# A change to a kernel

A Trainium2 kernel in Tile. Each change is traced through the code before it is run; then its result is given, and at the end why.

## The inputs

From the reference program:

~~~python
D_MODEL = 1024
BATCH = 1
SEQ = 512
DEPTH = 2
GRID_W = 64
CTX_LEN = 256
EPS = 1e-6
NA_HEADS = 8
NA_HEAD_DIM = 64
NA_WIDTH = NA_HEADS * NA_HEAD_DIM
NA_WIN_R = 8
NA_WIN_C = 16
NA_QBLOCK_C = 16
NA_KBAND_C = NA_QBLOCK_C + NA_WIN_C
POOL_WINDOWS = (2, 4, 8, 16)
POOL_GROUP = 128
POOL_WIDTH = POOL_GROUP * len(POOL_WINDOWS)
MLA_HEADS = 8
MLA_NOPE = 64
MLA_ROPE = 32
MLA_V = 64
MLA_Q_RANK = 512
MLA_KV_RANK = 256
MLA_QBLOCK = 128
ROPE_BASE = 10000.0
N_BRANCH = 3
BRANCH_W = 512
D_FF = 2816
CONV_W = 3
IN_SIZES = (NA_WIDTH, NA_WIDTH, NA_WIDTH, POOL_WIDTH, MLA_Q_RANK, MLA_KV_RANK, MLA_ROPE, N_BRANCH * D_MODEL)
IN_COLS = 3 * NA_WIDTH + POOL_WIDTH + MLA_Q_RANK + MLA_KV_RANK + MLA_ROPE + N_BRANCH * D_MODEL
kernel_name = 'hybrid_dit_na_pool_mla_block'
_drawn_inputs = setup_inputs
def setup_inputs(seed: int = 0) -> dict:
    key = jax.random.key(seed)
    ks = jax.random.split(key, 24)
    f32 = jnp.float32
    def nrm(k, shape, s):
        return jax.random.normal(k, shape, f32) * s
    def gain(k, n):
        return 1.0 + 0.05 * jax.random.normal(k, (DEPTH, n), f32)
    return {
        'x': nrm(ks[0], (BATCH, SEQ, D_MODEL), 1.0),
        'c': nrm(ks[1], (BATCH, D_MODEL), 1.0),
        'ctx': nrm(ks[2], (BATCH, CTX_LEN, D_MODEL), 1.0),
        'c_ctx': nrm(ks[3], (D_MODEL,), 1.0),
        'w_ada': nrm(ks[4], (DEPTH, D_MODEL, 6 * D_MODEL), 0.5 * D_MODEL ** -0.5),
        'b_ada': nrm(ks[5], (DEPTH, 6 * D_MODEL), 0.02),
        'norm_pre1': gain(ks[6], D_MODEL),
        'norm_post1': gain(ks[7], D_MODEL),
        'norm_pre2': gain(ks[8], D_MODEL),
        'norm_post2': gain(ks[9], D_MODEL),
        'w_in': nrm(ks[10], (DEPTH, D_MODEL, IN_COLS), D_MODEL ** -0.5),
        'na_rpb': nrm(ks[11], (DEPTH, NA_HEADS, 2 * NA_WIN_R - 1, 2 * NA_WIN_C - 1), 0.1),
        'pool_w': nrm(ks[12], (DEPTH, len(POOL_WINDOWS), POOL_GROUP, POOL_GROUP), POOL_GROUP ** -0.5),
        'pool_scale': 1.0 + 0.1 * jax.random.normal(ks[13], (DEPTH, POOL_WIDTH), f32),
        'mla_q_norm': gain(ks[14], MLA_Q_RANK),
        'w_uq': nrm(ks[15], (DEPTH, MLA_Q_RANK, MLA_HEADS * (MLA_NOPE + MLA_ROPE)), MLA_Q_RANK ** -0.5),
        'mla_kv_norm': gain(ks[16], MLA_KV_RANK),
        'w_ukv': nrm(ks[17], (DEPTH, MLA_KV_RANK, MLA_HEADS * (MLA_NOPE + MLA_V)), MLA_KV_RANK ** -0.5),
        'w_branch': nrm(ks[18], (DEPTH, N_BRANCH, BRANCH_W, D_MODEL), BRANCH_W ** -0.5),
        'w_o': nrm(ks[19], (DEPTH, D_MODEL, D_MODEL), D_MODEL ** -0.5),
        'w_up': nrm(ks[20], (DEPTH, D_MODEL, 2 * D_FF), D_MODEL ** -0.5),
        'conv_w': nrm(ks[21], (DEPTH, CONV_W, 2 * D_FF), CONV_W ** -0.5),
        'conv_b': nrm(ks[22], (DEPTH, 2 * D_FF), 0.02),
        'w_down': nrm(ks[23], (DEPTH, D_FF, D_MODEL), D_FF ** -0.5),
    }
def setup_inputs(seed=0):
    import zlib
    import numpy as np
    out = dict(_drawn_inputs(seed))
    spreads = {}
    factors = {'norm_post1': 2.743,
     'norm_post2': 2.789,
     'na_rpb': 8.0,
     'mla_q_norm': 8.0,
     'mla_kv_norm': 8.0,
     'conv_b': 5.55}
    for name, (base, spread) in spreads.items():
        noise = np.random.default_rng([zlib.crc32(name.encode()), seed]).standard_normal(out[name].shape)
        drawn = base * np.exp(spread * noise) if base else spread * noise
        out[name] = jnp.asarray(drawn.astype(out[name].dtype))
    for name, factor in factors.items():
        out[name] = (out[name] * factor).astype(out[name].dtype)
    return out
~~~

## The kernel

This version passes the check below. Parts that the changes do not touch are left out, as marked.

~~~python
import math
from contextlib import ExitStack
import concourse.bass as bass
import concourse.tile as tile
from concourse import mybir
from concourse.masks import make_identity
F32 = mybir.dt.float32
F32R = mybir.dt.float32r
AF = mybir.ActivationFunctionType
ALU = mybir.AluOpType
AX = mybir.AxisListType
PSUM = bass.MemoryType.PSUM
DRAM = bass.MemoryType.DRAM
D = 1024
KD = 8
SX = 512
SC = 256
NL = 2
EPS = 1e-6
FF = 2816
NFT = FF // 128
NEG = -1.0e30
HP = 100
BC = 704
PACE0, PACE1 = 12000.0, 6000.0
POOL_NORM = ()
# ... lines 27 to 33 stand in the diff
NWIN = 47
BIAS_OF_BLOCK = (0, 1, 1, 2)
BAND0 = (0, 8, 24, 32)
class Need:
    def __init__(self, reads=(), takes=(), at=0.0):
        self.reads, self.takes, self.at = reads, takes, at
class Sched:
    HOP = 230.0
    SLACK = 1500.0
    def __init__(self):
        self.t = 0.0
        self.ready, self.last, self.slots, self.slot_of = {}, {}, {}, {}
        self.busy = {}
        self.npool, self.by = 0, {}
        self.back, self.end = None, 0.0
    def pool(self, pool, bufs):
        return _Pool(self, pool, bufs)
    def took(self, key, bufs, name):
        sl = self.slots.setdefault(key, [])
        war = 0.0
        if len(sl) >= bufs:
            old = min(sl, key=lambda x: self.last.get(x, 0.0))
            sl.remove(old)
            war = self.last.get(old, 0.0)
        sl.append(name)
        self.ready[name] = self.last[name] = war
    def free_at(self, key, bufs):
        sl = self.slots.get(key, [])
        return 0.0 if len(sl) < bufs else min(self.last.get(x, 0.0) for x in sl) + self.HOP
    def put(self, eng, start, dur):
        q = self.busy.setdefault(eng, [])
        while len(q) > 40:
            q.pop(0)
        lo = q[0][0] if q else 0.0
        start = max(start, lo)
        for n, (a, b) in enumerate(q):
            if start + dur <= a:
                q.insert(n, (start, start + dur))
                return start + dur
            start = max(start, b)
        q.append((start, start + dur))
        return start + dur
    def op(self, eng, dur, outs, ins, late=0.0):
        t = 0.0
        for x in ins + outs:
            if x in self.ready:
                t = max(t, self.ready[x] + (120.0 if self.by.get(x) == eng else 200.0))
        e = self.end = self.put(eng, t, dur)
        for x in ins + outs:
            if x in self.ready:
                self.last[x] = max(self.last[x], e)
        for x in outs:
            if x in self.ready:
                self.ready[x], self.by[x] = e + late, eng
    def pe(self, dur, out, ins):
        for x in ins:
            if x in self.ready:
                self.t = max(self.t, self.ready[x] + self.HOP)
        if out in self.ready:
            self.t = max(self.t, self.ready[out])
        self.t += dur
        for x in ins + [out]:
            if x in self.ready:
                self.last[x] = max(self.last[x], self.t)
        if out in self.ready:
            self.ready[out], self.by[out] = self.t, "T"
    def when(self, w):
        t = w.at
        for x in w.reads:
            t = max(t, self.ready.get(x.name, 0.0) + self.HOP + self.SLACK)
        for p, tag, bufs in w.takes:
            t = max(t, p.free_at(tag, bufs))
        return t
    def step(self, u):
        w = next(u[3])
        u[2] = w if callable(w) or isinstance(w, Need) else self.t + w
    def run(self, gens):
        live = [[p, n, 0.0, g] for n, (p, g) in enumerate(gens)]
        while live:
            best = None
            for u in live + ([self.back] if self.back else []):
                w = u[2]
                if callable(w):
                    if not w():
                        continue
# ... lines 119 to 142 left out
class _Pool:
    def __init__(self, sch, pool, bufs):
        self.sch, self.pool, self.bufs = sch, pool, bufs
        sch.npool += 1
        self.id = sch.npool
    def tile(self, shape, dt, tag=None, bufs=None, name=None):
        kw = {} if bufs is None else {"bufs": bufs}
        t = self.pool.tile(shape, dt, tag=tag or name, name=name, **kw)
        self.sch.took((self.id, tag or name), bufs or self.bufs, t.name)
        return t
    def free_at(self, tag, bufs):
        return self.sch.free_at((self.id, tag), bufs or self.bufs)
class _Eng:
# ... lines 156 to 158 left out
    def __getattr__(self, op):
        f = getattr(self.eng, op)
        def call(*a, **kw):
            r = f(*a, **kw)
            outs, ins, n, psum, ptr = [], [], 0, False, 0
            for k, v in list(enumerate(a)) + list(kw.items()):
                if hasattr(v, "shape") and hasattr(v, "name"):
                    (outs if k in ("out", "accum_out", 0) else ins).append(v.name)
                    m = 1
                    for d in v.shape[1:]:
# ... lines 169 to 172 left out
            if self.key == "D":
                self.sch.op("D", 4.0 * n * kw["out"].shape[0] / DRATE, outs, ins, 2000.0)
# ... lines 175 to 185 left out
class _NC:
    def __init__(self, sch, nc):
        self.vector = _Eng(sch, "V", nc.vector)
        self.scalar = _Eng(sch, "A", nc.scalar)
        self.gpsimd = _Eng(sch, "P", nc.gpsimd)
        self.sync = _Eng(sch, "D", nc.sync)
        self.tensor = nc.tensor
def body(tc, I, out):
    sch = Sched()
    nc = _NC(sch, tc.nc)
    es = ExitStack()
    def mm(out, lhsT, rhs, start, stop):
        n = 1
        for d in rhs.shape[1:]:
            n *= d
        sch.pe(max(n, 256) * 0.4167 + 2.5 if rhs.dtype == F32R else max(n, 16) * 1.667, out.name, [lhsT.name, rhs.name])
        nc.tensor.matmul(out=out, lhsT=lhsT, rhs=rhs, start=start, stop=stop)
    def tr(out, in_):
        sch.pe(109, out.name, [in_.name])
        nc.tensor.transpose(out=out, in_=in_, identity=ident)
    const = es.enter_context(tc.tile_pool(name="const", bufs=1))
    dram = es.enter_context(tc.tile_pool(name="dram", bufs=1, space=DRAM))
    wp = sch.pool(es.enter_context(tc.tile_pool(name="wp", bufs=1)), 1)
    sm = es.enter_context(tc.tile_pool(name="sm", bufs=8))
    ad = es.enter_context(tc.tile_pool(name="ad", bufs=1))
    psum = {}
    pes = [ExitStack()]
    def psum_pools(name, nmm, n1):
        pes[0].close()
        pes[0] = ExitStack()
        psum["mm"] = sch.pool(pes[0].enter_context(tc.tile_pool(name="mm" + name, bufs=nmm, space=PSUM, reuse_waits="tile")), nmm)
        if n1:
            psum["p1"] = sch.pool(pes[0].enter_context(tc.tile_pool(name="p1" + name, bufs=n1, space=PSUM, reuse_waits="tile")), n1)
    class _P:
        def __init__(self, k):
            self.k = k
        def tile(self, *a, **kw):
            return psum[self.k].tile(*a, **kw)
        def free_at(self, tag, bufs):
            return psum[self.k].free_at(tag, bufs)
    pmm, ps1 = _P("mm"), _P("p1")
    MM, P1 = (pmm, "mm", None), (ps1, "p1", None)
    psum_pools("h", 3, 2)
    man = ExitStack()
    man.enter_context(tc.manual_schedule(engines={mybir.EngineType.PE}))
    ident = const.tile([128, 128], F32, name="ident")
    make_identity(tc.nc, ident)
    ones = const.tile([128, 128], F32, name="ones")
    nc.vector.memset(ones, 1.0)
    sel = const.tile([128, 4], F32, name="sel")
    nc.vector.memset(sel, 0.0)
    nc.vector.memset(sel[:, 0:1], 1.0)
    nc.vector.memset(sel[:, 3:4], 1.0)
    mhalf = const.tile([128, 8], F32, name="mhalf")
    nc.vector.memset(mhalf, -0.5)
    rope_c = const.tile([128, 768], F32, name="rope_c")
    xs = [dram.tile([SX, D], F32, name=f"xs{i}") for i in range(3)]
    cs = [dram.tile([SC, D], F32, name=f"cs{i}") for i in range(2)]
    moda = [dram.tile([2, 6 * D], F32, name=f"moda{i}") for i in range(NL)]
    accd = [dram.tile([8, 128, 768], F32, name=f"accd{i}") for i in range(NL)]
    gated = [dram.tile([8, 128, 768], F32, name=f"gated{i}") for i in range(NL)]
    cnt = {"lo": 0}
    def split(src, n, hi, lo, eng=None, scale=None):
        if scale is not None:
            nc.scalar.activation(out=hi, in_=src, func=AF.Copy, scale=scale)
            nc.vector.scalar_tensor_tensor(out=lo, in0=src, scalar=scale, in1=hi.bitcast(F32),
                                           op0=ALU.mult, op1=ALU.subtract)
            return
        nc.scalar.copy(out=hi, in_=src)
        cnt["lo"] += 1
        e = eng or (nc.gpsimd if cnt["lo"] % 3 == 0 else nc.vector)
        e.tensor_sub(out=lo, in0=src, in1=hi.bitcast(F32))
    class W:
        def __init__(self, src, shape, scale=None):
            self.src, self.shape, self.scale = src, shape, scale
            self.raw = self.w = None
            self.n = 1
            for s_ in shape:
                self.n *= s_
        def dma(self):
# ... lines 266 to 277 stand in the diff
                else:
                    r = lambda t: t[:, :n].rearrange("p (a k c) -> p a k c", a=self.shape[0], k=self.shape[1])
                self.w, self.whi, self.wlo = (r(hi), r(lo)), hi, lo
            return self.w
    def dense(tasks):
        ws = []
        for w, _ in tasks:
            if w is not None and w not in ws:
                ws.append(w)
        pos = {id(w): n for n, w in enumerate(ws)}
        def ahead(n):
            for m in range(n, min(n + 2, len(ws))):
                ws[m].dma()
            if n < len(ws):
                ws[n].prep()
        ahead(0)
        seen = set()
        for w, g in tasks:
            if w is not None:
                w.prep()
                if id(w) not in seen:
                    seen.add(id(w))
                    ahead(pos[id(w)] + 1)
                yield Need([w.whi, w.wlo], [MM])
            yield from g(w.w if w is not None else None)
    def parts(T):
        return [(0, SX), (SX, T)] if T > SX else [(0, T)]
    def mm3(ps, w, mov, nk, T):
        (wh, wl), (mh, ml) = w, mov
        n = 0
        for k in range(nk):
            for ww, mv in ((wh, ml), (wh, mh), (wl, mh)):
                for a, b in parts(T):
                    mm(out=ps[:, a:b], lhsT=ww[:, k, :], rhs=mv[:, k, a:b], start=n == 0, stop=n == 3 * nk - 1)
                n += 1
            if k < nk - 1:
                yield 0
    def evac(ps, hi, lo, scale=None):
        if scale is None:
            nc.scalar.copy(out=hi, in_=ps)
            nc.vector.tensor_sub(out=lo, in0=ps, in1=hi.bitcast(F32))
        else:
            nc.scalar.activation(out=hi, in_=ps, func=AF.Copy if isinstance(scale, float) else AF.Identity, scale=scale)
            nc.vector.scalar_tensor_tensor(out=lo, in0=ps, scalar=scale, in1=hi.bitcast(F32),
                                           op0=ALU.mult, op1=ALU.subtract)
    def rstd_of(ss, ss2=None):
        r = sm.tile([128, 1], F32, tag="rstd", name="rstd")
        nc.gpsimd.tensor_scalar(out=r, in0=ss, scalar1=1.0 if ss2 is None else ss2, scalar2=D * EPS,
                                op0=ALU.mult if ss2 is None else ALU.add, op1=ALU.add)
        nc.gpsimd.tensor_tensor(out=r, in0=r, in1=mhalf[:, 0:1], op=ALU.pow)
        return r
    st = const.tile([128, 8, 2], F32, name="st")
    tch = sm.tile([128, 16], F32, tag="tch", bufs=2, name="tch")
    cin = sm.tile([128, 16], F32, tag="cin", bufs=1, name="cin")
    nc.sync.dma_start(out=cin, in_=I["c2"])
    nc.scalar.activation(out=tch, in_=cin, func=AF.Tanh, scale=0.5)
    nc.vector.scalar_tensor_tensor(out=tch, in0=tch, scalar=1.0, in1=cin, op0=ALU.add, op1=ALU.mult)
    nc.vector.tensor_scalar_mul(out=st.rearrange("p k s -> p (k s)"), in0=tch, scalar1=0.5)
    def ada_end(l, ch, ps, ns):
        sec, half = ch // 2, ch % 2
        gain = {1: "norm_pre1", 2: "norm_post1", 4: "norm_pre2", 5: "norm_post2"}.get(sec)
        cols = slice(ch * 512, (ch + 1) * 512)
        bt = ad.tile([2, 512], F32, tag="adab", bufs=1, name="adab")
        nc.sync.dma_start(out=bt, in_=I["b_ada2"][l, :, cols])
        rt = ad.tile([2, 512], F32, tag="adar", bufs=1, name="adar")
        nc.vector.tensor_add(out=rt, in0=ps[0:2, :], in1=bt)
        if gain is not None:
            gt = ad.tile([2, 512], F32, tag="adag", bufs=1, name="adag")
            nc.sync.dma_start(out=gt, in_=I[gain][l, :, half * 512:(half + 1) * 512])
            nc.gpsimd.tensor_scalar(out=gt, in0=gt, scalar1=32.0, scalar2=None, op0=ALU.mult)
            add = 1.0 if sec in (1, 4) else 0.0
            nc.vector.scalar_tensor_tensor(out=rt, in0=rt, scalar=add, in1=gt, op0=ALU.add, op1=ALU.mult)
        nc.sync.dma_start(out=moda[l][0:ns, cols], in_=rt[0:ns])
    def ada_raw(l, ch, q):
        raw = wp.tile([128, 1024], F32, tag="raw", bufs=3, name="rawa")
        nc.sync.dma_start(out=raw, in_=I["w_ada"][l, ch, q])
        return raw
    def ada_back(items, pace):
        for l, ch, ns in items:
            accs = [ad.tile([128, 512], F32, tag="adacc", bufs=2, name="adacc") for _ in range(ns)]
            for q in range(4):
                raw = ada_raw(l, ch, q)
                yield Need([raw])
                for k in (2 * q, 2 * q + 1):
                    w = raw[:, (k % 2) * 512:(k % 2 + 1) * 512]
                    for s in range(ns):
                        sc = st[:, k, s:s + 1]
# ... lines 365 to 372 left out
            for s in range(ns):
                mm(out=ps[0:2, :], lhsT=sel[:, 2 * s:2 * s + 2], rhs=accs[s], start=s == 0, stop=s == ns - 1)
# ... lines 375 to 391 left out
            ps = ps1.tile([128, 512], F32, tag="p1", name="hps")
            for k in range(4):
                tr(ps[:, k * 128:(k + 1) * 128], t[:, (4 * g + k) * 128:(4 * g + k + 1) * 128])
            pv = ps.rearrange("p (k c) -> p k c", k=4)
            evac(pv, hhi[:, 4 * g:4 * g + 4, tt * 128:(tt + 1) * 128], hlo[:, 4 * g:4 * g + 4, tt * 128:(tt + 1) * 128])
    def softmax_tail(P, n, s):
        r = sm.tile([128, 1], F32, tag="rs", name="rs")
        nc.vector.reciprocal(out=r, in_=s)
        nc.vector.tensor_scalar_mul(out=P[:, :n], in0=P[:, :n], scalar1=r)
    def transpose_n(P, n):
        ps = ps1.tile([128, 512], F32, tag="p1", name="tps")
        for i in range(n):
            tr(ps[:, i * 128:(i + 1) * 128], P[:, i * 128:(i + 1) * 128])
        return ps
    def first2(w0, w1, mov, T, dst):
        ws = (w0.prep(), w1.prep())
        for _ in ws:
            dst.append(pmm.tile([128, 1024], F32, tag="mm", name="f2ps"))
        bounds = [(a, a + 256) for a in range(0, T, 256)]
        n = [0, 0]
        for a, b in bounds:
            tts = range(a // 128, b // 128)
            yield lambda: all(t in tokens for t in tts)
            yield Need(at=max(tokens[t] for t in tts) + sch.HOP)
            for q in range(2):
                (wh, wl), (mh, ml) = ws[q], mov
                c = 0
                for k in range(8):
                    for ww, mv in ((wh, ml), (wh, mh), (wl, mh)):
                        mm(out=dst[q][:, a:b], lhsT=ww[:, k, :], rhs=mv[:, k, a:b], start=c == 0, stop=c == 23)
                        c += 1
                yield 0
    tokens = {}
    def token_chain(g, tt):
        yield from g
        tokens[tt] = sch.end
    SIDES = ("left", "right")
    hes = ExitStack()
    hp = hes.enter_context(tc.tile_pool(name="hp0", bufs=1, side="left", reuse_waits="tile"))
    hhi = hp.tile([128, KD, 768], F32R, tag="hhi", name="hhi")
    hlo = hp.tile([128, KD, 768], F32R, tag="hlo", name="hlo")
    f2 = []
    with tc.tile_pool(name="pre0", bufs=1, side="right", reuse_waits="tile") as pre:
        pre = sch.pool(pre, 1)
        sel34 = pre.tile([34, 2], F32, name="sel34")
        nc.vector.memset(sel34, 0.0)
        nc.vector.tensor_copy(out=sel34[0:2], in_=ident[0:2, 0:2])
        nc.vector.tensor_copy(out=sel34[32:34], in_=ident[32:34, 32:34])
        st34 = pre.tile([128, 8, 34], F32R, name="st34")
        nc.gpsimd.memset(st34.bitcast(F32), 0.0)
        nc.vector.tensor_copy(out=st34[:, :, 0:2], in_=st)
        nc.vector.tensor_sub(out=st34[:, :, 32:34], in0=st, in1=st34[:, :, 0:2].bitcast(F32))
        adac = pre.tile([128, 3, 8], F32, name="adac")
        nc.sync.dma_start(out=adac, in_=I["ada_c"])
        nc.vector.tensor_scalar(out=adac[:, 0], in0=adac[:, 0], scalar1=32.0, scalar2=None, op0=ALU.mult)
        nc.vector.tensor_scalar(out=adac[:, 1], in0=adac[:, 1], scalar1=1.0, scalar2=None, op0=ALU.add)
        NRAW = 5
        xnt = pre.tile([128, KD, 768], F32, tag="xnt", name="xnt")
        raws, xin = {}, {}
        def raw_load(n):
            if n < 16:
                raws[n] = pre.tile([128, 1024], F32, tag="raw0", bufs=NRAW, name="raw0")
                nc.sync.dma_start(out=raws[n], in_=I["w_ada0"][n // 2, n % 2])
        def x_load(i):
            xin[i] = pre.tile([128, D], F32, tag="xt", bufs=6, name="xt")
            src, r = (I["x"], i) if i < 4 else (I["ctx"], i - 4)
            nc.sync.dma_start(out=xin[i], in_=src[r * 128:(r + 1) * 128, :])
        w0 = [W(I["w_in"][0, W_U + 3 - n], (8, 128)) for n in range(2)]
        for f, n in START:
            (raw_load, x_load, lambda n: w0[n].dma())[f](n)
        ahl, evs, col = {}, {}, {}
        def x_prep(i):
            xt = xin[i]
            ss = sm.tile([128, 1], F32, tag="ss", name="ss")
            sq = pre.tile([128, D], F32, tag="sq", name="sq")
            nc.scalar.activation(out=sq, in_=xt, func=AF.Square, accum_out=ss)
            r = rstd_of(ss)
            nc.vector.tensor_scalar_mul(out=xt, in0=xt, scalar1=r)
        def x_turn(i):
# ... lines 471 to 481 stand in the diff
                ahl[n] = hi, lo
        def ada_mm(n):
            if n >= 16:
                return
            b, q = n // 2, n % 2
            if q == 0:
                evs[b] = [ps1.tile([128, 512], F32, tag="p1", name="adaps")]
# ... lines 489 to 511 stand in the diff
                nc.scalar.activation(out=hhi[:, b, c], in_=xnt[:, b, c], func=AF.Identity, scale=A, bias=B)
                nc.vector.tensor_scalar(out=xnt[:, b, c], in0=xnt[:, b, c], scalar1=A, scalar2=B, op0=ALU.mult, op1=ALU.add)
                nc.vector.tensor_sub(out=hlo[:, b, c], in0=xnt[:, b, c], in1=hhi[:, b, c].bitcast(F32))
        def u_mm(b):
            if b == 0:
                f2.extend(pmm.tile([128, 1024], F32, tag="mm", name="f2ps") for _ in range(2))
            for c in (slice(0, SX), slice(SX, 768)):
                for q in range(2):
                    wh, wl = w0[q].prep()
                    for n, (ww, mv) in enumerate(((wh, hhi), (wl, hhi), (wh, hlo))):
                        mm(out=f2[q][:, c], lhsT=ww[:, b, :], rhs=mv[:, b, c], start=b + n == 0, stop=b + n == 9)
        ada_split(0)
# ... lines 524 to 556 stand in the diff
        last = l == NL - 1
        TA = 768
        TQ = SX if last else 768
        NTT = TQ // 128
        h = (hhi, hlo)
        sA, sB = SIDES if l == 0 else SIDES[::-1]
        def pool_(st_, name, side, bufs=1):
            return sch.pool(st_.enter_context(tc.tile_pool(name=f"{name}{l}", bufs=bufs, side=side, reuse_waits="tile")), bufs)
        def win(i, scale=None):
            return W(I["w_in"][l, i], (8, 128), scale)
        if l == 0:
            nc.sync.dma_start(out=rope_c, in_=I["rope_c"])
        gn = sm.tile([128, 10], F32, tag="gn", bufs=2, name="gn")
        nc.sync.dma_start(out=gn, in_=I["gains"][l])
        qn, kvn, pscale = gn[:, 0:4], gn[:, 4:6], gn[:, 6:10]
        nc.vector.tensor_scalar_mul(out=qn, in0=qn, scalar1=ATT_SCALE)
        def gate(w, tgt):
            ps = pmm.tile([128, 1024], F32, tag="mm", name="gps")
            yield from mm3(ps, w, h, 8, TQ)
            nc.scalar.activation(out=tgt, in_=ps[:, :TQ], func=AF.Tanh, scale=0.5)
        def branch(w, o, tg):
            ps = pmm.tile([128, 1024], F32, tag="mm", name="mps")
            yield from mm3(ps, w, o, 4, TQ)
            return nc.vector.scalar_tensor_tensor(out=tg, in0=tg, scalar=1.0, in1=ps[:, :TQ], op0=ALU.add, op1=ALU.mult)
        OFF = ((16, 0, SX), (16 + SX + 16, SX, SC))
        NP = 16 + SX + 16 + (SC + 16 if not last else 0)
        strs = OFF[:1] if last else OFF
        pbe = ExitStack()
        pb = pool_(pbe, "pb", sB)
        ophi = pb.tile([128, 4, TQ], F32R, tag="ophi", name="ophi")
        oplo = pb.tile([128, 4, TQ], F32R, tag="oplo", name="oplo")
        pool_d = {}
        def pool_u(g, ps=None):
            def run(w):
                p = ps
                if p is None:
                    p = pmm.tile([128, 1024], F32, tag="mm", name="ups")
                    yield from mm3(p, w, h, 8, TQ)
                eng = nc.vector if g > 1 else nc.gpsimd
                u = pb.tile([128, 816], F32, tag="u", bufs=2, name="u")
                eng.memset(u[:, :NP], 0.0)
                for o, t0, n in strs:
                    nc.scalar.copy(out=u[:, o:o + n], in_=p[:, t0:t0 + n])
                s = u
                for step in range(g + 1):
                    s2 = pb.tile([128, 816], F32, tag="s", bufs=2, name="s")
                    eng.memset(s2[:, 0:8], 0.0)
                    eng.memset(s2[:, NP - 8:NP], 0.0)
                    if step == 0:
                        eng.tensor_add(out=s2[:, 8:NP - 8], in0=s[:, 7:NP - 9], in1=s[:, 8:NP - 8])
                    else:
                        q = 1 << (step - 1)
                        eng.tensor_add(out=s2[:, 8:NP - 8], in0=s[:, 8 - q:NP - 8 - q], in1=s[:, 8 + q:NP - 8 + q])
                    s = s2
                ic = pb.tile([128, 768], F32, tag="ic", bufs=2, name="ic")
                nc.sync.dma_start(out=ic, in_=I["icnt"][g:g + 1, :].to_broadcast([128, 768]))
                dd = pb.tile([128, 768], F32, tag="dd", bufs=2, name="dd")
                for o, t0, n in strs:
                    nc.vector.tensor_mul(out=dd[:, t0:t0 + n], in0=s[:, o:o + n], in1=ic[:, t0:t0 + n])
                    nc.vector.tensor_sub(out=dd[:, t0:t0 + n], in0=dd[:, t0:t0 + n], in1=u[:, o:o + n])
                dh = pb.tile([128, 1, TQ], F32R, tag="dh", bufs=4, name="dh")
                dl = pb.tile([128, 1, TQ], F32R, tag="dl", bufs=4, name="dl")
                split(dd[:, :TQ], TQ, dh[:, 0], dl[:, 0], nc.vector)
                pwr = pb.tile([128, 128], F32, tag="pwr", bufs=4, name="pwr")
                nc.sync.dma_start(out=pwr, in_=I["pool_w"][l, g])
                pwh = pb.tile([128, 1, 128], F32R, tag="pwh", bufs=4, name="pwh")
                pwl = pb.tile([128, 1, 128], F32R, tag="pwl", bufs=4, name="pwl")
                split(pwr, 128, pwh[:, 0], pwl[:, 0], nc.vector)
                pool_d[g] = (pwh, pwl), (dh, dl)
            return run
        def pool_mix(g):
            def run(_):
                ps = pmm.tile([128, 1024], F32, tag="mm", name="pwps")
                yield from mm3(ps, *pool_d[g], 1, TQ)
                evac(ps[:, :TQ], ophi[:, g], oplo[:, g], pscale[:, g:g + 1])
            return run
        def blk(t):
            return t.rearrange("p (b r c) -> p b r c", b=8, r=8)
        def rowm(t):
            return t.rearrange("p (r b c) -> p b r c", b=8, r=8)
        def evac_na(ps, hi, lo, T):
            evac(rowm(ps[:, :SX]), blk(hi[:, :SX]), blk(lo[:, :SX]))
            if T > SX:
                evac(ps[:, SX:T], hi[:, SX:T], lo[:, SX:T])
        qkvt = {}
        def na_proj(p, which):
            def run(w):
                T = TQ if which == "q" else TA
                ps = pmm.tile([128, 1024], F32, tag="mm", name=which + "ps")
                yield from mm3(ps, w, h, 8, T)
                if which != "v":
                    hi = na.tile([128, 768], F32R, tag="qkv", bufs=10, name=which + "h")
                    lo = na.tile([128, 768], F32R, tag="qkv", bufs=10, name=which + "l")
                    evac_na(ps, hi, lo, T)
                    qkvt[p, which] = (hi, lo)
                    return
                v = na.tile([128, 768], F32, tag="qkv", bufs=10, name="v")
                nc.scalar.copy(out=blk(v[:, :SX]), in_=rowm(ps[:, :SX]))
                nc.scalar.copy(out=v[:, SX:], in_=ps[:, SX:TA])
                qkvt[p, "v"] = v
            return run
        def na_vt(p):
            def run(_):
# ... lines 660 to 663 left out
                for i0 in range(0, 10, 4):
# ... lines 665 to 668 left out
                    nc.scalar.copy(out=vt[:, i0:i0 + n, :], in_=tp[:, :n * 128].rearrange("p (k c) -> p k c", k=n))
# ... lines 670 to 674 left out
        def na_unit(p, e, j):
# ... lines 676 to 678 left out
            rows = slice(64 * e, 64 * e + 64)
# ... lines 680 to 687 left out
            for c0 in (0, 256):
                k0 = 8 * BAND0[j] if c0 == 0 else SX
                for n, (a, b) in enumerate(((0, 1), (0, 0), (1, 0))):
                    mm(out=S[:, c0:c0 + 256], lhsT=(qh, ql)[a][rows, 128 * j:128 * j + 128],
                       rhs=(kh, kl)[b][rows, k0:k0 + 256], start=n == 0, stop=n == 2)
# ... lines 693 to 708 left out
            nc.scalar.copy(out=PT, in_=tp)
            yield Need([PT])
            for i in range(4):
                iv = 2 * j + i if i < 2 else 6 + i
                mm(out=ops[rows, j * 128:(j + 1) * 128], lhsT=vt[:, iv, rows], rhs=PT[:, i * 128:(i + 1) * 128],
# ... lines 714 to 718 left out
        def na_ctx_unit(p, e):
# ... lines 720 to 722 left out
            rows = slice(64 * e, 64 * e + 64)
            S = ps1.tile([128, 512], F32, tag="p1", name="Sc")
            for qt in range(2):
                for n, (a, b) in enumerate(((0, 1), (0, 0), (1, 0))):
                    mm(out=S[:, qt * 256:(qt + 1) * 256], lhsT=(qh, ql)[a][rows, SX + qt * 128:SX + (qt + 1) * 128],
                       rhs=(kh, kl)[b][rows, SX:768], start=n == 0, stop=n == 2)
# ... lines 729 to 742 left out
            nc.scalar.copy(out=PT, in_=tp)
            yield Need([PT], [P1])
            opc = ps1.tile([128, 512], F32, tag="p1", name="opc")
            for qt in range(2):
                for i in range(2):
                    mm(out=opc[rows, qt * 128:(qt + 1) * 128], lhsT=vt[:, 8 + i, rows],
                       rhs=PT[:, (2 * qt + i) * 128:(2 * qt + i + 1) * 128], start=i == 0, stop=i == 1)
            evac(opc[rows, 0:256], nahi[rows, p, SX:768], nalo[rows, p, SX:768])
# ... lines 751 to 814 left out
        for p in range(4):
            us = [(e, j) for e in range(2) for j in range(4)] + ([] if last else [("c", 0), ("c", 1)])
            for e, j in us:
                units.append((p, (lambda p=p, j=j: na_ctx_unit(p, j)) if e == "c" else (lambda p=p, e=e, j=j: na_unit(p, e, j))))
        def stream():
            while units:
                p = units[0][0]
                if p not in ready:
                    yield lambda p=p: p in ready
                    continue
# ... lines 825 to 844 left out
        def kr_task(w):
            ps = pmm.tile([128, 1024], F32, tag="mm", name="krps")
# ... lines 847 to 853 left out
        def c_task(key, i, T):
            def run(w):
                ps = pmm.tile([128, 1024], F32, tag="mm", name="cps")
# ... lines 857 to 868 left out
        def c_norm1(key, nt, T):
            def run(_):
# ... lines 871 to 873 left out
                for i in range(nb):
                    mm(out=ps[:, i:i + 1], lhsT=tot[:, i * 128:(i + 1) * 128], rhs=ones[:, 0:1], start=True, stop=True)
# ... lines 876 to 880 left out
                for i in range(nb):
                    rb = cr.tile([128, 128], F32, tag="rb", bufs=6, name="rb")
                    nc.gpsimd.tensor_scalar(out=rb, in0=ones, scalar1=rc[:, i:i + 1], scalar2=None, op0=ALU.mult)
                    cst[key, "rb"].append(rb)
                yield 0
            return run
        def c_norm2(key, nt, T, gg, dh, dl):
            def run(_):
                nb = T // 128
                yield Need(cst[key, "rb"], [MM])
                rs = pmm.tile([128, 1024], F32, tag="mm", name="rsps")
                for i in range(nb):
                    mm(out=rs[:, i * 128:(i + 1) * 128], lhsT=cst[key, "rb"][i], rhs=ident, start=True, stop=True)
# ... lines 894 to 927 left out
        for e, ro in ((0, 64), (1, 32)):
            kk = krt[ro:ro + 32]
            nc.scalar.copy(out=Kt[e][0][ro:ro + 32], in_=kk)
            nc.vector.tensor_sub(out=Kt[e][1][ro:ro + 32], in0=kk, in1=Kt[e][0][ro:ro + 32].bitcast(F32))
        ml = pool_(mes, "ml", sB, 2)
        V = ml.tile([128, 6, 8, 128], F32R, tag="V", bufs=1, name="V")
        def v_task(w):
            wvh, wvl = w
            for tt in range(6):
                ps = ps1.tile([128, 512], F32, tag="p1", name="vps")
                n = 0
                for k in range(2):
                    for a, b in ((ckh, wvl), (ckh, wvh), (ckl, wvh)):
                        mm(out=ps, lhsT=a[:, k, tt * 128:(tt + 1) * 128], rhs=b[:, k, :], start=n == 0, stop=n == 5)
# ... lines 942 to 947 left out
        def piece(wk, mov, nk, a, b, res):
            yield Need((), [P1])
            ps = ps1.tile([128, 512], F32, tag="p1", name="pps")
            res.append(ps[:, :b - a])
            n = 0
            for k in range(nk):
                for ww, mv in ((0, 1), (0, 0), (1, 0)):
                    mm(out=res[-1], lhsT=wk[ww][:, k, :], rhs=mov[mv][:, k, a:b], start=n == 0, stop=n == 3 * nk - 1)
# ... lines 956 to 959 left out
        def rope_task(g):
            def run(w):
                rh = ml.tile([128, TQ], F32R, tag="rh", bufs=1, name="rh")
                rl = ml.tile([128, TQ], F32R, tag="rl", bufs=1, name="rl")
                for a, b in parts(TQ):
                    ts = []
                    for q, tab in enumerate((rope_c, rope_s)):
# ... lines 967 to 970 left out
                        ts.append(t[:, :b - a])
                    nc.gpsimd.tensor_add(out=ts[0], in0=ts[0], in1=ts[1])
                    nc.scalar.copy(out=rh[:, a:b], in_=ts[0])
# ... lines 974 to 976 left out
        def pair_task(p):
            def run(w):
                for key, mov, nk, k0, T in (("k", (ckh, ckl), 2, 4, TA), ("q", (cqh, cql), 4, 0, TQ)):
                    hi = ml.tile([128, T], F32R, tag=key + "h", bufs=1, name=key + "h")
                    lo = ml.tile([128, T], F32R, tag=key + "l", bufs=1, name=key + "l")
                    for a, b in parts(T):
                        r = []
                        yield from piece((w[0][:, k0:], w[1][:, k0:]), mov, nk, a, b, r)
                        evac(r[0], hi[:, a:b], lo[:, a:b])
                    staged[key] = (hi, lo)
# ... lines 987 to 1006 left out
        def scores(hd, qp, q2):
            e = hd % 2
            kr0, kr1 = KR[e]
            S = pmm.tile([128, 1024], F32, tag="mm", name="S")
            mx = sm.tile([128, 6], F32, tag="mx", name="mxm")
            P = ml.tile([128, 768], F32, tag="P", bufs=NP_, name="P")
            if q2 is not None:
                qs = slice(qp * 256 + q2 * 128, qp * 256 + (q2 + 1) * 128)
                for n, (a, b) in enumerate(((0, 1), (0, 0), (1, 0))):
                    for c0, c1 in ((0, SX), (SX, 768)):
                        mm(out=S[:, c0:c1], lhsT=Qt[e][a][kr0:kr1, qs], rhs=Kt[e][b][kr0:kr1, c0:c1], start=n == 0, stop=n == 2)
# ... lines 1018 to 1020 left out
            else:
                for z in range(2):
                    for n, (a, b) in enumerate(((0, 1), (0, 0), (1, 0))):
                        mm(out=S[:, z * 256:(z + 1) * 256], lhsT=Qt[e][a][kr0:kr1, SX + z * 128:SX + (z + 1) * 128],
# ... lines 1025 to 1044 left out
        def apply(hd, qp):
# ... lines 1046 to 1071 left out
            for i in range(nkt):
                for t in (pth, ptl):
                    mm(out=po[:, 0:256], lhsT=V[:, k0 + i, hd, :], rhs=t[:, i, :], start=n == 0, stop=n == 2 * nkt - 1)
                    n += 1
            o1 = ml.tile([128, 256], F32, tag="o1", bufs=1, name="o1")
            nc.scalar.copy(out=o1[0:64], in_=po[64:128, 0:256])
# ... lines 1078 to 1104 left out
        mhi = mt.tile([128, KD, 768], F32R, tag="mhi", name="mhi")
        mlo = mt.tile([128, KD, 768], F32R, tag="mlo", name="mlo")
# ... lines 1107 to 1109 left out
        for p in range(4):
            nc.scalar.copy(out=omhi[:, p], in_=om[:, p])
# ... lines 1112 to 1127 left out
        with tc.tile_pool(name=f"mg{l}", bufs=2, side=sB, reuse_waits="tile") as mg_:
            mg_ = sch.pool(mg_, 2)
            def mla_merge(d):
                def m(w):
# ... lines 1132 to 1139 left out
                    late.append((d, ac))
# ... lines 1141 to 1155 left out
        with tc.tile_pool(name=f"wo{l}", bufs=1, side=sA, reuse_waits="tile") as wo:
# ... lines 1157 to 1171 left out
            def wo_task():
                G = [load_mod(l, 2, s, wo, f"m2{s}") for s in range(NTT // 4 + (NTT % 4 > 0))]
                for hf in range(2):
# ... lines 1175 to 1179 left out
                    for tt in range(NTT):
                        ps = pmm.tile([128, 1024], F32, tag="mm", name="yps")
                        n = 0
                        for k in range(8):
                            for a, b in ((mhi, ws[k][1]), (mhi, ws[k][0]), (mlo, ws[k][0])):
                                mm(out=ps[:, 0:512], lhsT=a[:, k, tt * 128:(tt + 1) * 128], rhs=b,
# ... lines 1186 to 1211 left out
        def up_task(n):
            def run(w):
                if n < 2:
                    ps = f2[n]
                else:
                    ps = pmm.tile([128, 1024], F32, tag="mm", name="ffps")
# ... lines 1218 to 1237 left out
                for hf in range(2):
# ... lines 1239 to 1243 left out
                    wd.append((wh, wl))
                gts[it] = (gh, gl, wd)
            return run
        def down(tt, its, first):
            ps = pmm.tile([128, 1024], F32, tag="mm", name="dps")
            for hf in range(2):
                n = 0
                for it in its:
                    gh, gl, wd = gts[it]
                    for a, b in ((gh, wd[hf][1]), (gh, wd[hf][0]), (gl, wd[hf][0])):
                        mm(out=ps[:, hf * 512:(hf + 1) * 512], lhsT=a[:, tt * 128:(tt + 1) * 128], rhs=b,
# ... lines 1255 to 1257 left out
            if first:
                nc.scalar.copy(out=y[:, tt], in_=ps)
# ... lines 1260 to 1269 left out
        for gi, gs in enumerate(groups):
            its = list(range(it, it + gs))
            tasks += up[2 * it:2 * it + 2]
            if pend is not None:
                tasks.append((None, down_task(pend, pend[0] == 0)))
# ... lines 1275 to 1283 left out
        with tc.tile_pool(name=f"po{l}", bufs=1, side=sA, reuse_waits="tile") as po_:
# ... lines 1285 to 1288 left out
            def end_down():
                parts3 = {}
                def half(tt, hf, its):
                    if (tt, hf) not in parts3:
                        parts3[tt, hf] = pmm.tile([128, 1024], F32, tag="mm", name="dps")
                    ps = parts3[tt, hf]
                    for it in its:
                        gh, gl, wd = gts[it]
                        for n, (a, b) in enumerate(((gh, wd[hf][1]), (gh, wd[hf][0]), (gl, wd[hf][0]))):
                            mm(out=ps[:, 0:512], lhsT=a[:, tt * 128:(tt + 1) * 128], rhs=b,
# ... lines 1299 to 1347 left out
def _arrays(i):
# ... lines 1349 to 1370 left out
    rows = np.broadcast_to(r8, (8, 8))
    qr = np.concatenate([rows.ravel()] * 2)[:, None]
    kr_ = np.concatenate([rows.ravel()] * 4)[None, :]
# ... lines 1374 to 1377 left out
    for j in (0, 1, 3):
# ... lines 1379 to 1384 left out
        rp.append(padded[:, :, rr, rc].reshape(2, 8, 128, 256))
# ... lines 1386 to 1404 left out
    ab = lambda t: np.stack([t[..., :FF].reshape(t.shape[:-1] + (NFT, 128)), t[..., FF:].reshape(t.shape[:-1] + (NFT, 128))], -2)
    wu = ab(f["w_up"]).reshape(2, 8, 128, 44, 128)
    a["w_up"] = c(wu.transpose(0, 3, 2, 1, 4).reshape(2, 44, 128, 1024))
    cw = np.concatenate([f["conv_w"], f["conv_b"][:, None, :]], 1)
    a["conv"] = c(ab(cw).reshape(2, 4, 44, 128).transpose(0, 3, 2, 1))
# ... lines 1410 to 1421 left out
    for win in (2, 4, 8, 16):
        r = []
        for L in (SX, SC):
            tt = np.arange(L)
            r.append(1.0 / (np.clip(tt + win // 2, 0, L) - np.clip(tt - win // 2, 0, L)))
        ic.append(np.concatenate(r))
    a["icnt"] = c(np.stack(ic).astype(np.float32))
    return a
def kernel(**inputs):
# ... lines 1431 to 1435 left out
    for name, a in _arrays(inputs).items():
        arrays[f"in_{name}"] = a
        I[name] = nc.dram_tensor(f"in_{name}", a.shape, mybir.dt.from_np(a.dtype), kind="ExternalInput").ap()
# ... lines 1439 to 1443 left out
~~~

## The check

Each version is built for the chip and then run in the instruction-level simulator with its race detector on. The run must end, and the outputs must be finite and agree with the reference within bounds. A version can fail by a data race, a semaphore race, a deadlock, NaN or inf, wrong values, a read of memory that it has not written, or a refusal by the build. The simulator fills memory that was never written with NaN and refuses most reads of bytes that still belong to an earlier tile. Tile gives a tile its slot at its first write; tiles of one tag take their slots in the order in which the code first writes them, while other ready work may be reordered; a deadlock over slots is found when the kernel is built.

## Change 1, to the kernel above

~~~diff
--- before.py
+++ after.py
@@ -27,7 +27,8 @@
 KGAP = 800.0
 T_PRI, S_PRI, K_PRI = 2, 0, 1
 DRATE = 360.0
-APOOL = (1, 5, 9, 13)
+APOOL = (7, 9, 11, 13)
+NF, XDVE = 3, (1, 3, 5)
 START = [(0, 0), (1, 0), (0, 1), (1, 1), (1, 2), (1, 3), (1, 4), (1, 5), (0, 2), (2, 0), (0, 3), (2, 1), (0, 4)]
 ATT_SCALE = 96 ** -0.5
 W_Q, W_K, W_V, W_U, W_CQ, W_CKV, W_KR, W_G = 0, 4, 8, 12, 16, 20, 22, 23
@@ -266,12 +267,12 @@
             if self.raw is None:
                 self.raw = wp.tile([128, 1024], F32, tag="raw", bufs=3, name="raw")
                 nc.sync.dma_start(out=self.raw[:, :self.n], in_=self.src)
-        def prep(self):
+        def prep(self, pool=wp):
             if self.w is None:
                 self.dma()
                 n = self.n
-                hi = wp.tile([128, 1024], F32R, tag="whl", bufs=4, name="whi")
-                lo = wp.tile([128, 1024], F32R, tag="whl", bufs=4, name="wlo")
+                hi = pool.tile([128, 1024], F32R, tag="whl", bufs=4, name="whi")
+                lo = pool.tile([128, 1024], F32R, tag="whl", bufs=4, name="wlo")
                 split(self.raw[:, :n], n, hi[:, :n], lo[:, :n], scale=self.scale)
                 if len(self.shape) == 2:
                     r = lambda t: t[:, :n].rearrange("p (k c) -> p k c", k=self.shape[0])
@@ -471,11 +472,12 @@
             ps = pmm.tile([128, 1024], F32, tag="mm", name="xps")
             for k in range(KD):
                 tr(ps[:, k * 128:(k + 1) * 128], xin[i][:, k * 128:(k + 1) * 128])
-            nc.scalar.copy(out=xnt[:, :, i * 128:(i + 1) * 128], in_=ps.rearrange("p (k c) -> p k c", k=KD))
+            (nc.vector.tensor_copy if i in XDVE else nc.scalar.copy)(out=xnt[:, :, i * 128:(i + 1) * 128],
+                                                                     in_=ps.rearrange("p (k c) -> p k c", k=KD))
         def ada_split(n):
-            if n < 16:
-                hi = pre.tile([128, 1024], F32R, tag="ahl", bufs=8, name="ahi")
-                lo = pre.tile([128, 1024], F32R, tag="ahl", bufs=8, name="alo")
+            if 2 * NF <= n < 16:
+                hi = pre.tile([128, 1024], F32R, tag="ahl", bufs=6, name="ahi")
+                lo = pre.tile([128, 1024], F32R, tag="ahl", bufs=6, name="alo")
                 nc.scalar.copy(out=hi, in_=raws[n])
                 (nc.gpsimd if n in APOOL else nc.vector).tensor_sub(out=lo, in0=raws[n], in1=hi.bitcast(F32))
                 raw_load(n + NRAW)
@@ -489,23 +491,34 @@
             ps = evs[b][0]
             for kk in range(4):
                 k = 4 * q + kk
+                if b < NF:
+                    mm(out=ps[0:2, 0:256], lhsT=st[:, k, :], rhs=raws[n][:, kk * 256:(kk + 1) * 256], start=k == 0, stop=k == 7)
+                    continue
                 for x, w in enumerate(ahl[n]):
                     mm(out=ps[0:34, 0:256], lhsT=st34[:, k, :], rhs=w[:, kk * 256:(kk + 1) * 256],
                        start=k + x == 0, stop=k + x == 8)
+            if b < NF:
+                raw_load(n + NRAW)
             if q:
+                rows = 2 if b < NF else 34
                 ev = pre.tile([34, 256], F32, tag="ev", bufs=2, name="ev")
-                nc.vector.tensor_copy(out=ev, in_=ps[0:34, 0:256])
-                evs[b].append(ev)
+                nc.vector.tensor_copy(out=ev[0:rows], in_=ps[0:rows, 0:256])
+                evs[b].append(ev[0:rows])
         def column(b):
             if b >= KD:
                 return
             ps, ev = evs[b]
             for z in range(2):
-                mm(out=ps[:, 256 + 2 * z:258 + 2 * z], lhsT=ev[:, z * 128:(z + 1) * 128], rhs=sel34, start=True, stop=True)
-            ab = pre.tile([128, 4], F32, tag="ab", bufs=3, name="ab")
+                mm(out=ps[:, 256 + 2 * z:258 + 2 * z], lhsT=ev[:, z * 128:(z + 1) * 128], rhs=sel34[0:ev.shape[0]], start=True, stop=True)
+            ab = pre.tile([128, 4], F32, tag="ab", bufs=4, name="ab")
             nc.vector.tensor_scalar(out=ab[:, 0:2], in0=ps[:, 256:258], scalar1=adac[:, 1, b:b + 1],
                                     scalar2=adac[:, 0, b:b + 1], op0=ALU.add, op1=ALU.mult)
             nc.vector.tensor_scalar(out=ab[:, 2:4], in0=ps[:, 258:260], scalar1=adac[:, 2, b:b + 1], scalar2=None, op0=ALU.add)
+            col[b] = ab
+        def mod(b):
+            if b >= KD:
+                return
+            ab = col[b]
             for s in range(2):
                 c = slice(0, SX) if s == 0 else slice(SX, 768)
                 A, B = ab[:, s:s + 1], ab[:, 2 + s:3 + s]
@@ -524,33 +537,37 @@
         x_prep(0)
         ada_split(1)
         x_prep(1)
+        ada_mm(0)
         x_turn(0)
-        ada_mm(0)
         x_prep(2)
+        ada_mm(1)
         x_turn(1)
         x_prep(3)
-        ada_mm(1)
+        x_prep(4)
         x_turn(2)
+        x_turn(3)
+        column(0)
         ada_split(2)
-        x_prep(4)
-        x_turn(3)
-        ada_split(3)
         x_prep(5)
+        ada_mm(2)
         x_turn(4)
         x_turn(5)
-        column(0)
-        w0[0].prep()
-        ada_mm(2)
-        w0[1].prep()
+        mod(0)
+        ada_split(3)
+        ada_mm(3)
+        w0[0].prep(pre)
         ada_split(4)
-        ada_mm(3)
+        w0[1].prep(pre)
         ada_split(5)
+        column(1)
+        mod(1)
         for b in range(KD):
             ada_mm(2 * b + 4)
             ada_mm(2 * b + 5)
-            column(b + 1)
             ada_split(2 * b + 6)
             ada_split(2 * b + 7)
+            column(b + 2)
+            mod(b + 2)
             u_mm(b)
     sch.background(ada_back([(0, ch, 2) for ch in range(4, 12)], PACE0))
     for l in range(NL):
~~~

### Trace

1. The diff, hunk by hunk.
 - Constants: `APOOL` becomes (7, 9, 11, 13), with new `NF = 3` and `XDVE = (1, 3, 5)`.
 - `prep` takes a pool, so tag `whl` may live in `pre` as well as in `wp`.
 - `x_turn` evacuates tiles 1, 3 and 5 through VectorE.
 - `ada_split` now acts only for n = 6..15, and tag `ahl` drops from 8 to 6 buffers.
 - `ada_mm` for b < 3 multiplies the fp32 `raws[n]` by `st` into `ps[0:2, 0:256]`, then calls `raw_load(n + NRAW)`. `ev` is sliced to 2 or 34 rows.
 - `column` slices `sel34`, `ab` goes to 4 buffers, and the modulation moves into `mod`, which reads `col[b]`.
 - The driver order is rewritten, with `column(b + 2)` and `mod(b + 2)` inside the loop.

2. Names. `col` already exists in `ahl, evs, col = {}, {}, {}`. The default `pool=wp` is evaluated after `wp` is assigned. `pre` is rebound to `sch.pool(pre, 1)`, whose `tile` accepts tag, bufs and name. `XDVE` and `NF` are module constants. All of these resolve.

3. Is every `raws[n]` loaded once, before it is read? `START` loads 0..4. `ada_mm(0..5)` loads 5..10, and `ada_split(6..15)` loads 11 upward, with `if n < 16` stopping after 15. `ada_mm(5)` reads raw 5, loaded in `ada_mm(0)`. `ada_split(6)` reads raw 6, loaded in `ada_mm(1)`. `ada_split(15)` reads raw 15, loaded in `ada_split(10)`. No index is skipped or repeated.

4. Can the five `raw0` slots lock? Raw 5 is requested after the four matmuls of `ada_mm(0)`, the last readers of raw 0. Raw 9 follows the reads of raw 4, raw 10 those of raw 5, and raw 11 follows the copy and subtraction on raw 6. Each request comes after the last reader of the slot it needs, and Tile adds the wait from that reader to the load.

5. `ahl`. The first splits are 6 and 7, in loop trip 0, giving 4 tiles. Trip 1 runs `ada_mm(6)`, `ada_mm(7)` and then splits 8 and 9. Pair 8 takes the third pair of slots and pair 9 waits for the matmuls of 6. In trip 4, splits 14 and 15 follow `ada_mm(12)` and `(13)`, and trip 5 reads them. Calls `ada_split(0..5)` are empty, and `ada_mm` for n < 6 leaves by `continue` before `enumerate(ahl[n])`. Six buffers suffice.

6. The fp32 product. `st` is F32 [128, 8, 2], so `st[:, k, :]` is [128, 2] and the moving slice of `raws[n]` is [128, 256] F32. The output takes 256 columns of one bank. `start` holds at k = 0 and `stop` at k = 7. Does another start in that bank cut the sum between q = 0 and q = 1? Between `ada_mm(0)` and `ada_mm(1)` the only matmul work is `x_turn(0)`, in an `mm` tile. Between `ada_mm(2)` and `(3)` come turns 4 and 5, again in `mm`; `column(0)` precedes `ada_mm(2)` and uses another `p1` tile. Between 4 and 5 nothing intervenes. The accumulation survives.

7. `ev` with two rows. The copy fills rows 0 and 1, and the appended `ev[0:rows]` gives `lhsT` [2, 128] against `sel34[0:2]`, the 2x2 identity copied from `ident[0:2, 0:2]`. K is 2 on both sides, and rows 2..33 of that tile are unread. For b ≥ 3 all 34 rows come from the matmul; `st34` was memset to zero, so rows 2..31 are zeros. Values agree: the direct product replaces the split one.

8. `column` starts two matmuls at columns 256 and 258 in the bank holding the evacuated 0:256. The Trainium skill's page "PSUM — Partial Sum Buffer" says a start clears bits, not data. The second start leaves the first pair's values in place, and the reads of 256:260 follow both.

9. `p1` has 2 slots. Tile b=0 is released by `column(0)`, b=1 is taken by `ada_mm(2)`, b=2 by `ada_mm(4)` after `column(0)`. Tile b=3, in trip 1, needs b=1 released, and `column(1)` stands before the loop. Tile b=4 in trip 2 needs b=2, whose `column(2)` is in trip 0. Since PE keeps code order, an inverted pair here would hang; none is inverted. `ev` with 2 buffers follows the same spans.

10. Does `mod` run before its data? `mod(0)` follows `x_turn(5)`, so all of `xnt[:, 0, :]` is written; `mod(1)` follows `column(1)`, which follows `ada_mm(3)`. Trip b runs `mod(b + 2)` before `u_mm(b)`, so `u_mm(0)` uses channel 0 and `u_mm(7)` uses channel 7, modulated in trip 5. `column(8)` and `column(9)` return. In code order at most one `ab` tile waits for its `mod` at a time, against 4 buffers.

11. `x_turn` order is prep 0, 1, turn 0, prep 2, turn 1, prep 3, 4, turns 2, 3, prep 5, turns 4, 5: each prep precedes its turn. The VectorE copy reads a two-bank PSUM tile and writes fp32 SBUF. `mm` holds 3 tiles of 2 banks and `p1` 2 banks, 8 in all, and `u_mm(0)` takes two `mm` slots after the turns. GpSimd's subtractions at the new `APOOL` touch SBUF only.

12. `w0[q].prep(pre)`: four `whl` tiles in 4 slots, read by `u_mm` inside the `with`. The later bare `w0[q].prep()` returns the cached `self.w`. Whether a later task names `w0` is not printed; `pool_u` with a given `ps` never reads its `w`.

13. Space, rounded to 32 bytes. `pre`: 32 + 1088 + 96 + 24576 (`xnt`) + 20480 (`raw0`) + 24576 (`xt`) + 4096 (`sq`) + 24576 (`ahl`) + 16384 (`whl`) + 2048 (`ev`) + 128 (`ab`) = 118080. `hp0` is 49152, `wp` 28672 printed, `ad` 10240 printed, `const` 4224. The sum is 210368. The Trainium skill's page "SBUF — State Buffer" gives about 208 KiB, about 212,800 bytes, leaving about 2,400. Printed `sm` tags are `rstd`, `ss`, `rs` and `mx` at 256 each, `tch` 128, `gn` 128 and `cin` 64, or 1344. That leaves about 1,100 for tags in left-out lines, so the full total cannot be formed, but the printed tiles fit.

14. Weighing. No race, order cycle or unwritten read appears. The riskiest new access is the two-row `ev` against `sel34`, closed by `rhs=sel34[0:ev.shape[0]]`; the slot reuse of `raw0` is closed by the load after the matmuls. The remaining risk is a build refusal for space, with roughly 1.1 KiB of printed margin. The forecast is a pass.

Verdict before the run: it passes the check (chance of passing: 85 in 100).

### Result

The version passed the check.

## Why change 1 passed

A near version read memory that it had not written, or went out of bounds:

~~~text
RuntimeError: Attempt to read data for sbuf tensor xnt_129 (id: 19) accessed memory that's uninitialized
~~~

From that version to this one:

~~~diff
--- before.py
+++ after.py
@@ -515,4 +515,9 @@
                                     scalar2=adac[:, 0, b:b + 1], op0=ALU.add, op1=ALU.mult)
             nc.vector.tensor_scalar(out=ab[:, 2:4], in0=ps[:, 258:260], scalar1=adac[:, 2, b:b + 1], scalar2=None, op0=ALU.add)
+            col[b] = ab
+        def mod(b):
+            if b >= KD:
+                return
+            ab = col[b]
             for s in range(2):
                 c = slice(0, SX) if s == 0 else slice(SX, 768)
@@ -548,4 +553,5 @@
         x_turn(4)
         x_turn(5)
+        mod(0)
         ada_split(3)
         ada_mm(3)
@@ -555,4 +561,5 @@
         ada_split(5)
         column(1)
+        mod(1)
         for b in range(KD):
             ada_mm(2 * b + 4)
@@ -561,4 +568,5 @@
             ada_split(2 * b + 7)
             column(b + 2)
+            mod(b + 2)
             u_mm(b)
     sch.background(ada_back([(0, ch, 2) for ch in range(4, 12)], PACE0))
~~~

The easiest place to break is the modulation of channel block 0. It reads `xnt[:, b, c]` for `slice(0, SX)` and then `slice(SX, 768)`, and `x_turn` writes only 128 columns per call.

The new order puts `column(0)` right after `x_turn(3)`, when just columns 0:512 are written. Columns 512:768 come from `x_turn(4)` and `x_turn(5)`. Tile cannot turn a read placed before its write in the code into a wait for that later write.

The passing version ends `column` with `col[b] = ab`, which needs only the four `ab` columns, and calls `mod(0)` after `x_turn(5)`.

In the near version those `xnt` reads stood inside `column`, so `column(0)` asked for 512:768 too early. Its message names `xnt_129` as uninitialized. It names no instruction; likely the ScalarE activation of the second slice, or the VectorE `tensor_scalar` beside it.

The deciding rule comes from the code order and that message. In the kernel before the change, `column(0)` stood after `x_turn(5)`, which protected the same read.

On a chip. No chip run of this version is shown, and a pass in the simulator leaves that open.

The trace in hindsight. The forecast was right. Step 10 decided it: `mod(0)` follows `x_turn(5)`, so all 768 columns of `xnt[:, 0, :]` are written first. Step 14 ranked the two-row `ev` as the riskiest access, while the near run points at the modulation's read of `xnt`, which step 10 had closed. The recount agrees: 118080 bytes for `pre`, 210368 in sum, about 2,400 left, 1344 for the printed `sm` tags, about 1,100 remaining. Step 13 could not form the full total because of left-out lines; the pass settles that doubt, since the build found space. Step 12 left the later users of `w0` open for the same reason; the run ended cleanly in the simulator.

To carry over. When a helper is moved earlier in code order, list every buffer slice that it reads and find the call that writes the last of them; if only part of its work is ready, check that the part reading the unfinished buffer stays behind that call.
